# Caching the split weights of the first tile in DRAM and reloading them in the later tiles

A Trainium2 kernel in raw Bass, reviewed for correctness before it was run.

## The reference

~~~python
import jax, jax.numpy as jnp
from jax import lax
import numpy as np
D_MODEL = 1024
BATCH = 1
SEQ = 2048
DEPTH = 1
DEC_BATCH = 8
DEC_SEQ = 8
PAST_LEN = 2048
PAGE_SIZE = 128
CONV_DIM = 1024
CONV_WIDTH = 3
N_HEADS = 8
N_KV_HEADS = 2
HEAD_DIM = 128
ATT_DIM = N_HEADS * HEAD_DIM
N_IDX_HEADS = 8
IDX_DIM = 64
TOPK_MAX = 256
Q_BLOCK = 128
EPS = 1e-6
NEG_INF = -1e30
kernel_name = "gated_conv_dsa_parallel_hybrid_step"
def _proj_sizes():
    return (CONV_DIM, CONV_DIM, CONV_DIM, CONV_DIM,
            ATT_DIM, N_KV_HEADS * HEAD_DIM, N_KV_HEADS * HEAD_DIM,
            N_IDX_HEADS * IDX_DIM, IDX_DIM, N_IDX_HEADS, ATT_DIM,
            D_MODEL, D_MODEL)
def _split_proj(p):
    offs = np.cumsum(np.array(_proj_sizes()))[:-1].tolist()
    return jnp.split(p, offs, axis=-1)
def _rms(x, g):
    xf = x.astype(jnp.float32)
    xf = xf * lax.rsqrt(jnp.mean(xf * xf, axis=-1, keepdims=True) + EPS)
    return xf.astype(x.dtype) * g
def _adaln(x, c, norm_g, w_mod, b_mod):
    mod = jax.nn.silu(c) @ w_mod + b_mod
    shift, scale, gate = jnp.split(mod, 3, axis=-1)
    h = _rms(x, norm_g) * (1 + scale[:, None, :]) + shift[:, None, :]
    return h, gate[:, None, :]
def _short_conv(prev, u, conv_w):
    t = u.shape[1]
    buf = jnp.concatenate([prev.astype(u.dtype), u], axis=1)
    y = conv_w[0] * buf[:, 0:t]
    for j in range(1, CONV_WIDTH):
        y = y + conv_w[j] * buf[:, j:j + t]
    return y, buf[:, -(CONV_WIDTH - 1):]
def _index_scores(qi, wi, kidx):
    s = jnp.einsum('btid,bsd->btis', qi.astype(jnp.float32), kidx.astype(jnp.float32)) * (IDX_DIM ** -0.5)
    w = wi.astype(jnp.float32) * (N_IDX_HEADS ** -0.5)
    return jnp.einsum('btis,bti->bts', jax.nn.relu(s), w)
def _sparse_attend(q, k_sel, v_sel, valid):
    b, t = q.shape[:2]
    qg = q.reshape(b, t, N_KV_HEADS, N_HEADS // N_KV_HEADS, HEAD_DIM).astype(jnp.float32)
    logits = jnp.einsum('btkgd,btnkd->btkgn', qg, k_sel.astype(jnp.float32)) * (HEAD_DIM ** -0.5)
    logits = jnp.where(valid[:, :, None, None, :], logits, NEG_INF)
    p = jax.nn.softmax(logits, axis=-1)
    o = jnp.einsum('btkgn,btnkd->btkgd', p, v_sel.astype(jnp.float32))
    return o.reshape(b, t, ATT_DIM).astype(q.dtype)
def _gather_rows(a, idx):
    return jax.vmap(lambda ab, ib: ab[ib])(a, idx)
def _prompt_attention(q, qi, wi, k, v, kidx):
    b, s = q.shape[:2]
    topk = min(TOPK_MAX, s // 4)
    nb = s // Q_BLOCK
    key_pos = jnp.arange(s)
    def blk(args):
        qb, qib, wib, pos = args
        sc = _index_scores(qib, wib, kidx)
        sc = jnp.where(key_pos[None, None, :] <= pos[None, :, None], sc, NEG_INF)
        _, idx = lax.top_k(sc, topk)
        valid = idx <= pos[None, :, None]
        return _sparse_attend(qb, _gather_rows(k, idx), _gather_rows(v, idx), valid)
    def to_blocks(a):
        return jnp.moveaxis(a.reshape((b, nb, Q_BLOCK) + a.shape[2:]), 1, 0)
    out = lax.map(blk, (to_blocks(q), to_blocks(qi), to_blocks(wi),
                        jnp.arange(s).reshape(nb, Q_BLOCK)))
    return jnp.moveaxis(out, 0, 1).reshape(b, s, ATT_DIM)
def _sample_attention(q, qi, wi, k_new, v_new, kidx_new, pool_k, pool_v, pool_kidx, page_table):
    db, t = q.shape[:2]
    n_pages = page_table.shape[1]
    page = pool_k.shape[1]
    past = n_pages * page
    total = past + t
    topk = min(TOPK_MAX, total // 4)
    kidx_past = pool_kidx[page_table].reshape(db, past, IDX_DIM)
    kidx_all = jnp.concatenate([kidx_past.astype(kidx_new.dtype), kidx_new], axis=1)
    qpos = past + jnp.arange(t)
    sc = _index_scores(qi, wi, kidx_all)
    sc = jnp.where(jnp.arange(total)[None, None, :] <= qpos[None, :, None], sc, NEG_INF)
    _, idx = lax.top_k(sc, topk)
    valid = idx <= qpos[None, :, None]
    in_past = idx < past
    pidx = jnp.minimum(idx, past - 1)
    phys = jax.vmap(lambda pt, i: pt[i])(page_table, pidx // page)
    off = pidx % page
    nidx = jnp.clip(idx - past, 0, t - 1)
    def pick(pool, new):
        old = pool[phys, off]
        cur = _gather_rows(new, nidx)
        return jnp.where(in_past[..., None, None], old.astype(new.dtype), cur)
    return _sparse_attend(q, pick(pool_k, k_new), pick(pool_v, v_new), valid)
def _layer(x, c, conv_prev, attend, norm_g, w_mod, b_mod, w_in, conv_w, q_norm, k_norm, w_pa, w_pb, w_out):
    b, t, _ = x.shape
    h, gate = _adaln(x, c, norm_g, w_mod, b_mod)
    (u_h, u_b, u_c, z_a, q, k, v, qi, ki, wi, z_b, g_a, g_b) = _split_proj(h @ w_in)
    q = _rms(q.reshape(b, t, N_HEADS, HEAD_DIM), q_norm)
    k = _rms(k.reshape(b, t, N_KV_HEADS, HEAD_DIM), k_norm)
    v = v.reshape(b, t, N_KV_HEADS, HEAD_DIM)
    qi = qi.reshape(b, t, N_IDX_HEADS, IDX_DIM)
    conv_out, conv_state = _short_conv(conv_prev, u_c * u_h, conv_w)
    branch_a = (u_b * conv_out) * jax.nn.silu(z_a)
    branch_b = attend(q, qi, wi, k, v, ki) * jax.nn.silu(z_b)
    merged = jax.nn.sigmoid(g_a) * (branch_a @ w_pa) + jax.nn.sigmoid(g_b) * (branch_b @ w_pb)
    y = x + gate * (merged @ w_out)
    return y, k, v, ki, conv_state
def setup_inputs(seed: int = 0) -> dict:
    key = jax.random.key(seed)
    ks = jax.random.split(key, 24)
    f32 = jnp.float32
    n_pages = PAST_LEN // PAGE_SIZE
    n_used = DEC_BATCH * n_pages
    n_phys = n_used + max(1, n_used // 4)
    p_cols = int(sum(_proj_sizes()))
    page_table = jax.random.permutation(ks[0], n_phys)[:n_used].reshape(DEC_BATCH, n_pages).astype(jnp.int32)
    nrm = lambda k, shape, s: jax.random.normal(k, shape, f32) * s
    return {
        "x_prompt": nrm(ks[1], (BATCH, SEQ, D_MODEL), 1.0),
        "x_sample": nrm(ks[2], (DEC_BATCH, DEC_SEQ, D_MODEL), 1.0),
        "c_prompt": nrm(ks[3], (BATCH, D_MODEL), 1.0),
        "c_sample": nrm(ks[4], (DEC_BATCH, D_MODEL), 1.0),
        "cache_k": nrm(ks[5], (DEPTH, n_phys, PAGE_SIZE, N_KV_HEADS, HEAD_DIM), 1.0),
        "cache_v": nrm(ks[6], (DEPTH, n_phys, PAGE_SIZE, N_KV_HEADS, HEAD_DIM), 1.0),
        "cache_kidx": nrm(ks[7], (DEPTH, n_phys, PAGE_SIZE, IDX_DIM), 1.0),
        "state_conv": nrm(ks[8], (DEPTH, DEC_BATCH, CONV_WIDTH - 1, CONV_DIM), 1.0),
        "page_table": page_table,
        "norm_g": 1.0 + nrm(ks[9], (DEPTH, D_MODEL), 0.05),
        "w_mod": nrm(ks[10], (DEPTH, D_MODEL, 3 * D_MODEL), 0.5 * D_MODEL ** -0.5),
        "b_mod": nrm(ks[11], (DEPTH, 3 * D_MODEL), 0.02),
        "w_in": nrm(ks[12], (DEPTH, D_MODEL, p_cols), D_MODEL ** -0.5),
        "conv_w": nrm(ks[13], (DEPTH, CONV_WIDTH, CONV_DIM), CONV_WIDTH ** -0.5),
        "q_norm": 1.0 + nrm(ks[14], (DEPTH, HEAD_DIM), 0.05),
        "k_norm": 1.0 + nrm(ks[15], (DEPTH, HEAD_DIM), 0.05),
        "w_proj_a": nrm(ks[16], (DEPTH, CONV_DIM, D_MODEL), CONV_DIM ** -0.5),
        "w_proj_b": nrm(ks[17], (DEPTH, ATT_DIM, D_MODEL), ATT_DIM ** -0.5),
        "w_out": nrm(ks[18], (DEPTH, D_MODEL, D_MODEL), D_MODEL ** -0.5),
    }
def reference(x_prompt, x_sample, c_prompt, c_sample, cache_k, cache_v, cache_kidx, state_conv, page_table,
              norm_g, w_mod, b_mod, w_in, conv_w, q_norm, k_norm, w_proj_a, w_proj_b, w_out):
    yp, ys = x_prompt, x_sample
    kp, vp, kip, cp = [], [], [], []
    kss, vss, kis, css = [], [], [], []
    for l in range(DEPTH):
        wl = (norm_g[l], w_mod[l], b_mod[l], w_in[l], conv_w[l], q_norm[l], k_norm[l],
              w_proj_a[l], w_proj_b[l], w_out[l])
        prev0 = jnp.zeros((yp.shape[0], CONV_WIDTH - 1, CONV_DIM), yp.dtype)
        yp, k1, v1, ki1, c1 = _layer(yp, c_prompt, prev0, _prompt_attention, *wl)
        kp.append(k1); vp.append(v1); kip.append(ki1); cp.append(c1)
        pk, pv, pki = cache_k[l], cache_v[l], cache_kidx[l]
        def attend_s(q, qi, wi, k, v, ki, pk=pk, pv=pv, pki=pki):
            return _sample_attention(q, qi, wi, k, v, ki, pk, pv, pki, page_table)
        ys, k2, v2, ki2, c2 = _layer(ys, c_sample, state_conv[l], attend_s, *wl)
        kss.append(k2); vss.append(v2); kis.append(ki2); css.append(c2)
    return (yp, ys, jnp.stack(kp), jnp.stack(vp), jnp.stack(kip), jnp.stack(cp),
            jnp.stack(kss), jnp.stack(vss), jnp.stack(kis), jnp.stack(css))
_drawn_inputs = setup_inputs
def setup_inputs(seed=0):
    import zlib
    import numpy as np
    out = dict(_drawn_inputs(seed))
    spreads = {}
    factors = {'cache_k': 6.474, 'cache_v': 5.188, 'cache_kidx': 5.534, 'q_norm': 8.0}
    for name, (base, spread) in spreads.items():
        noise = np.random.default_rng([zlib.crc32(name.encode()), seed]).standard_normal(out[name].shape)
        drawn = base * np.exp(spread * noise) if base else spread * noise
        out[name] = __import__('jax').numpy.asarray(drawn.astype(out[name].dtype))
    for name, factor in factors.items():
        out[name] = (out[name] * factor).astype(out[name].dtype)
    return out
~~~

## The kernel before

This version passed the check below.

Parts that the change does not touch are left out, as marked.

~~~python
from contextlib import ExitStack
import numpy as np
import concourse.bass as bass
from concourse import mybir
F32, F32R = mybir.dt.float32, mybir.dt.float32r
BF16, F16 = mybir.dt.bfloat16, mybir.dt.float16
U32, I32 = mybir.dt.uint32, mybir.dt.int32
ALU = mybir.AluOpType
ACT = mybir.ActivationFunctionType
AX_X = mybir.AxisListType.X
P = 128
D = 1024
SEQ = 2048
NSEQ, NNEW = 8, 8
PAGE = 128
NPAGES = 16
PAST = NPAGES * PAGE
RUN = PAST // P
PER_PAGE = PAGE // RUN
HEADS, KV, HD = 8, 2, 128
IH, ID = 8, 64
TOPK = 256
EPS = 1e-6
NEG = -1e30
TILE = 512
TILES = SEQ // TILE
BLOCKS = TILE // P
KC = D // P
NS = NSEQ * NNEW
STEPS = 28
ACT_COPIES = 3
LATE_COPIES = SEQ // (2 * P)
SIZES = [("uh", 1024), ("ub", 1024), ("uc", 1024), ("za", 1024), ("q", 1024), ("k", 256), ("v", 256),
         ("qi", 512), ("ki", 64), ("wi", 8), ("zb", 1024), ("ga", 1024), ("gb", 1024)]
OFFSET = {}
_at = 0
for _name, _size in SIZES:
    OFFSET[_name] = _at
    _at += _size
PROJ_A = [("ki", 0)] + [("k", h) for h in range(KV)] + [("v", h) for h in range(KV)] \
    + [("q", h) for h in range(HEADS)] + [("qi", i) for i in range(IH // 2)]
PROJ_B = [(n, f) for f in range(KC) for n in ("uh", "uc", "ub", "za")] \
    + [(n, f) for f in range(KC) for n in ("ga", "pa")] \
    + [("gb", f) for f in range(KC)] + [("zb", f) for f in range(KC)]
OUT_B = [("pb", f) for f in range(KC)]
OUT_Y = [("wo", f) for f in range(KC)]
GEMMS = [(t, n, f) for t in range(TILES) for n, f in PROJ_A + PROJ_B + OUT_B + OUT_Y]
def parts(t):
    return ("P", "S") if t == 0 else ("P",)
PRODUCTS = [(j, p) for j, (t, n, f) in enumerate(GEMMS) for p in parts(t)]
PBANK = {jp: i % 4 for i, jp in enumerate(PRODUCTS)}
class Signal:
    def __init__(self, sem, values, known, by=1):
        self.sem, self.values, self.known, self.by, self.n = sem, values, known, by, 0
    def mark(self, *event):
        self.n += self.by
        self.values[event] = self.n
        return self.sem, self.by
    def at(self, *event):
        return self.sem, self.values[event] if self.known else 1
    def end(self):
        return self.sem, max(self.values.values(), default=1)
def program(nc, ins, outs, plan):
    known = bool(plan)
    ctx = ExitStack()
    def signal(name, by=1):
        return Signal(ctx.enter_context(nc.semaphore(name)), plan.setdefault(name, {}), known, by)
    banks = plan.setdefault("banks", {})
    def bank(*key):
        return banks[key] if known else 4
    base = (nc.sbuf_base + 63) // 64 * 64
    cursor = [base]
# ... lines 73 to 84 left out
    KT = at("KT", [P, KV, SEQ], F32, rKT)
    V = at("V", [P, SEQ // P, KV * HD], F32, rV)
    KIH = at("KIH", [P, SEQ], F32R, rKH)
    KIL = at("KIL", [P, SEQ], F32R, rKL)
    HTH = at("HTH", [P, KC, TILE], F32R, rH)
    HTL = at("HTL", [P, KC, TILE], F32R, rH + 16384)
    LP = at("LP", [P, 2, 2, SEQ], F32, rH)
    BBH = at("BBH", [P, KC, TILE], F32R, rH)
    BBL = at("BBL", [P, KC, TILE], F32R, rH + 16384)
    WR = [at(f"WR{i}", [P, KC, P], F32, rW + 8192 * i) for i in range(3)]
    WLH = [at(f"WLH{i}", [P, 2, KC, P], F32R, rW + 8192 * i) for i in range(3)]
    WL, WH = ([a[:, part] for a in WLH] for part in range(2))
    XN = at("XN", [P, BLOCKS, D], F32, rB)
    SQ = [at(f"SQ{i}", [P, TILE], F32, rB + 2048 * i) for i in range(2)]
    RS = [at(f"RS{i}", [P, TILE], F32, rB + 2048 * (2 + i)) for i in range(2)]
    QO = [at(f"QO{i}", [P, TILE], F32, rB + 2048 * (4 + i)) for i in range(2)]
    KO = at("KO", [P, BLOCKS, P], F32, rB + 2048 * 6)
    KIO = at("KIO", [P, BLOCKS, ID], F32, rB + 2048 * 7)
    AS = at("AS", [P, 8, TILE], F32, rB + 16384)
    BAH = at("BAH", [P, KC, TILE], F32R, rB)
    BAL = at("BAL", [P, KC, TILE], F32R, rB + 16384)
    SZB = at("SZB", [P, KC, TILE], F32, rB)
    GB = at("GB", [P, KC, TILE], F32, rB + 16384)
    KLOW = at("KLOW", [P, KV, SEQ], F32R, rKT)
    KHIGH = at("KHIGH", [P, KV, SEQ], F32R, rB + 16384)
    XR = [at(f"XR{i}", [P, BLOCKS, P], F32, rB + 16384 + 2048 * i) for i in range(2)]
    YO = [at(f"YO{i}", [P, BLOCKS, P], F32, rB + 20480 + 2048 * i) for i in range(2)]
    QI = at("QI", [P, IH, TILE], F32R, rM)
    BB = at("BB", [P, HEADS, TILE], F32, rM)
    SC = at("SC", [P, BLOCKS, SEQ], F32, rS)
    MGH = at("MGH", [P, KC, TILE], F32R, rS)
    MGL = at("MGL", [P, KC, TILE], F32R, rS + 16384)
    MW = [at(f"MW{i}", [P, KC, P], F32, rS + 4096 * i) for i in range(8)]
    U = own("U", [P, TILE + 2])
    rT = region(5 * 2048)
    T = [at(f"T{i}", [P, TILE], F32, rT + 2048 * i) for i in range(5)]
    QU = [at(f"QU{i}", [P, 2, P], F32, rT + 3 * 2048 + 2048 * i) for i in range(2)]
    QLOW = [at(f"QLOW{i}", [P, 2, P], F32R, rT + 3 * 2048 + 2048 * i) for i in range(2)]
    QHIGH = [at(f"QHIGH{i}", [P, 2, P], F32R, rT + 3 * 2048 + 1024 + 2048 * i) for i in range(2)]
    rJ = region(4224)
    JUNK = at("JUNK", [P, PAST + NS], BF16, rJ)
    RB = [at(f"RB{i}", [P, 256], F32, rJ + 1024 * i) for i in range(2)]
    DG = [at(f"DG{i}", [P, 256], F32, rJ + 2048 + 1024 * i) for i in range(2)]
    GT = own("GT", [P, TILE], F16)
    BD = own("BD", [P, TILE], F16)
    ident = own("ident", [P, P])
    ones = own("ones", [P, P])
    COL = own("COL", [P, 58])
    MOD = own("MOD", [P, 24, 9])
    AM = own("AM", [P, KC, 9])
    WI = own("WI", [P, BLOCKS, IH])
    HALO = own("HALO", [P, KC, 2])
    SMALL = own("SMALL", [P, 96])
    PFX = own("PFX", [P, TILE])
    MROW = [PFX, T[1]]
# ... lines 140 to 142 left out
    EPSC = small(20, 1)
    LO, HI, MID, CNT, NEED, ABS = (small(24 + 6 * i, 5) for i in range(6))
    PM = small(60, 16).rearrange("p (u h c) -> p u h c", u=2, h=2)
    NM = small(76, 4).rearrange("p (u h) -> p u h", u=2)
    SUM = small(80, 4).rearrange("p (u h) -> p u h", u=2)
    RIN = small(84, 4).rearrange("p (u h) -> p u h", u=2)
    GE = own("GE", [P, 5], U32)
    LT = own("LT", [P, 5], U32)
# ... lines 151 to 175 left out
    CO = at("CO", [2, D], F32, rM + 12288)
# ... lines 177 to 180 left out
    PAIR = at("PAIR", [P, NS], F32, free_k[9] + 1536)
# ... lines 182 to 197 left out
    ROWS = at("ROWS", [58, P], F32, rT)
    C9 = at("C9", [9, D], F32, rM + 4096)
    ST16 = at("ST16", [2 * NSEQ, D], F32, rM + 8192)
    SCT = at("SCT", [P, KC, 9], F32, rM + 12288)
    TABLE = own("TABLE", [P, NSEQ], I32)
    PIECE = own("PIECE", [P, 1], I32)
    TABLEF = own("TABLEF", [P, NSEQ])
    PIECEF = own("PIECEF", [P, 1])
    ROW = own("ROW", [P, NSEQ], U32)
    ps = [ctx.enter_context(nc.psum_tensor(f"ps{i}", [P, TILE], F32)) for i in range(8)]
    rows_in = signal("rows_in", 16)
    mw_in = [signal(f"mw_in{i}", 16) for i in range(8)]
    x_in, xs_in = signal("x_in", 16), signal("xs_in", 16)
    biased, conv_t, conv_store, constants_v, xs_mod = (
        signal(n) for n in ("biased", "conv_t", "conv_store", "constants_v", "xs_mod"))
    abs_values = plan.setdefault("abs_values", {})
    PAIRS = range(NSEQ // 2)
    PAGE_USES = [(what, 2 * u + e) for u in PAIRS for what in "kv" for e in range(2)]
    page_slot = lambda *use: PAGE_USES.index(use) % 3
    KEY_GROUPS = [(e, kv, c) for e in range(2) for kv in range(KV) for c in range(4)]
    first_row = lambda e, kv: 64 * e + 32 * kv
    by_slot = lambda row: row.rearrange("t (q i) -> t i q", i=RUN)
    SAMPLE_ITEMS = NSEQ * 4 // 2
    sample_groups = lambda i: [divmod(n, 4) for n in (2 * i, 2 * i + 1)] if 0 <= i < SAMPLE_ITEMS else []
    AFTER_PAGES = range(len(PROJ_A) + len(PROJ_B), len(PROJ_A) + len(PROJ_B) + 3)
    w_in_ = [signal(f"w_in{i}", 16) for i in range(3)]
    q_in = [signal(f"q_in{i}", 16) for i in range(2)]
    ma_in = [signal(f"ma_in{i}", 16) for i in range(2)]
    xr_in = [signal(f"xr_in{i}", 16) for i in range(2)]
    table_in, table_row, piece, kx_dup = signal("table_in", 16), signal("table_row"), signal("piece"), signal("kx_dup")
    kx_in = [signal(f"kx_in{i}", 16) for i in range(2)]
    pg_in = [signal(f"pg_in{i}", 16) for i in range(3)]
    q_out = [signal(f"q_out{i}", 16) for i in range(2)]
    ma_out = [signal(f"ma_out{i}", 16) for i in range(2)]
    y_out = [signal(f"y_out{i}", 16) for i in range(2)]
    k_out, ki_out, v_out, s_out = (signal(n, 16) for n in ("k_out", "ki_out", "v_out", "s_out"))
    constants = signal("constants")
    dve_step, pool_step, act_step = signal("dve_step"), signal("pool_step"), signal("act_step")
    silu_c, prep_t, prep_c = signal("silu_c"), signal("prep_t"), signal("prep_c")
    mod_mm, mod_row, mod_t, mod_ready = signal("mod_mm"), signal("mod_row"), signal("mod_t"), signal("mod_ready")
    sumsq, var, root_x, xnorm = (signal(n) for n in ("sumsq", "var", "root_x", "xnorm"))
    x_t, x_mod, h_high, h_ready = (signal(n) for n in ("x_t", "x_mod", "h_high", "h_ready"))
    w_high, w_split = signal("w_high"), signal("w_split")
    product, evac = signal("product"), signal("evac")
    s_parts, s_parts_copy = signal("s_parts"), signal("s_parts_copy")
    aux_done, root, kt_ready, w8_ready, a_done = (
        signal(n) for n in ("aux_done", "root", "kt_ready", "w8_ready", "a_done"))
    idx_done, relu, scored, causal, mask = (signal(n) for n in ("idx_done", "relu", "scored", "causal", "mask"))
    kx_t, kx_high, kx_split, s_idx, s_sum, s_score_t = (
        signal(n) for n in ("kx_t", "kx_high", "kx_split", "s_idx", "s_sum", "s_score_t"))
    u_ready, taps, conv, ba_high, ba_ready, gate_mul = (
        signal(n) for n in ("u_ready", "taps", "conv", "ba_high", "ba_ready", "gate_mul"))
    qk, logits, row_max, expd, diag, p_t, p_copy, p_copy_a, pv, rb, rb_copy, attn, attn_z = (
        signal(n) for n in ("qk", "logits", "row_max", "expd", "diag", "p_t", "p_copy", "p_copy_a", "pv", "rb",
                            "rb_copy", "attn", "attn_z"))
    k_high, k_split, k_whole = (signal(n) for n in ("k_high", "k_split", "k_whole"))
    q_high, q_split = signal("q_high"), signal("q_split")
    gb_out, gb_in = signal("gb_out", 16), [signal(f"gb_in{i}", 16) for i in range(2)]
    bb_high, bb_low_pool, bb_low_dve = signal("bb_high"), signal("bb_low_pool"), signal("bb_low_dve")
    bb_ready_at = lambda t, k, p: (bb_low_dve if p == "P" and k % 2 else bb_low_pool).at(t, k if p == "P" else 0, p)
    merged, mg_ready = signal("merged"), signal("mg_ready")
    gated, y_t, y_sum = signal("gated"), signal("y_t"), signal("y_sum")
    s_bx, s_bx_copy, s_kt, s_kt_copy, s_qk, s_logits, s_exp, s_pt, s_pt_copy, s_scaled, s_pv, s_turned, s_attn, s_attn_z = (
        signal(n) for n in ("s_bx", "s_bx_copy", "s_kt", "s_kt_copy", "s_qk", "s_logits", "s_exp", "s_pt",
                            "s_pt_copy", "s_scaled", "s_pv", "s_turned", "s_attn", "s_attn_z"))
    q_scratch = nc.dram_tensor("q_scratch", [TILES, P, HEADS, TILE], F32).ap()
    gb_scratch = nc.dram_tensor("gb_scratch", [TILES, KC, P, TILE], F32).ap()
    ma_scratch = nc.dram_tensor("ma_scratch", [TILES, KC, P, TILE], F32).ap()
    def width(i):
        return (i + 1) * P
    def pieces(w):
        return [(c, min(TILE, w - c)) for c in range(0, w, TILE)]
    def weights(t, n, f):
        if n in ("pa", "pb", "wo"):
            src, col = ins[{"pa": "w_proj_a", "pb": "w_proj_b", "wo": "w_out"}[n]], f * P
        else:
            src, col = ins["w_in"], OFFSET[n] + f * P
        return src[0].rearrange("(k p) n -> p k n", p=P)[:, :, col:col + P]
    key_quarter = lambda t, f: (f // 4, slice(f % 4 * (t + 1) * P, (f % 4 + 1) * (t + 1) * P))
    key_quarters = lambda n, f: {1: [0, 1], 2: [2, 3], 3: [4], 4: [5], 5: [6], 6: [7]}.get(f, []) if n == "zb" else []
    UNITS = [(b, pr) for b in range(BLOCKS) for pr in range(HEADS // 2)]
    PT_USES = [(t, u, c) for t in range(TILES) for u, (b, pr) in enumerate(UNITS) for c in range((BLOCKS * t + b + 2) // 2)]
    PT_NUMBER = {use: n for n, use in enumerate(PT_USES)}
    p_use = lambda *use: PT_NUMBER[use]
    p_slot = lambda *use: PT_NUMBER[use] % 3
    on_act = lambda t, u, c: c < (LATE_COPIES if late_runs(t, u) else ACT_COPIES)
    p_copied = lambda t, u, c: (p_copy_a if on_act(t, u, c) else p_copy).at(t, u, c)
    def p_free(engine, t, u, c):
        before = p_use(t, u, c) - 3
        if before >= 0 and PT_USES[before][0] == t:
            engine.wait_ge(*pv.at(*PT_USES[before]))
    scores = lambda t: SC0 if t == 0 else SC
    late_blocks = lambda t: (2, 3) if t == TILES - 1 else ()
    late_runs = lambda t, u: [(b, r) for b in late_blocks(t) for r in range(4) if u == 4 * (b - 2) + r]
    index_blocks = lambda t: [b for b in range(BLOCKS) if width(BLOCKS * t + b) > TOPK]
    NORMED = [i for i, (n, f) in enumerate(PROJ_A) if n in ("k", "q")]
    s3 = lambda ap: ap.rearrange("p (s t) -> p s t", s=NSEQ)
    last_part = lambda t: parts(t)[-1]
    block = ctx.enter_context(nc.Block())
    @block.sync
    def _(sp):
        def load_w(j):
            if j >= len(GEMMS):
                return
            if j >= 3:
                sp.wait_ge(*product.at(j - 3, last_part(GEMMS[j - 3][0])))
            sp.dma_start(WR[j % 3][:, :, :], weights(*GEMMS[j])).then_inc(*w_in_[j % 3].mark(j))
        def load_mw(f):
            if f >= 8:
                sp.wait_ge(*mod_mm.at(f - 8))
            sp.dma_start(MW[f % 8][:, :, :], ins["w_mod"][0].rearrange("(k p) n -> p k n", p=P)[:, :, f * P:f * P + P]
                         ).then_inc(*mw_in[f % 8].mark(f))
        def load_x(t):
            if t:
                sp.wait_ge(*attn_z.at(t - 1, UNITS[-1]))
            sp.dma_start(XN[:, :, :], ins["x_prompt"][0, t * TILE:(t + 1) * TILE].rearrange("(b p) d -> p b d", p=P)
                         ).then_inc(*x_in.mark(t, "P"))
            if t == 0:
                sp.dma_start(sXN[:, :], ins["x_sample"].rearrange("s t d -> (s t) d")).then_inc(*x_in.mark(t, "S"))
        def row(name):
            a = ins[name]
            return a.rearrange("a (k p) -> (a k) p", p=P)
        for a, n, src in ((0, 8, row("norm_g")), (8, 24, row("b_mod")),
                          (32, 24, ins["conv_w"][0].rearrange("w (k p) -> (w k) p", p=P)),
                          (56, 1, ins["q_norm"]), (57, 1, ins["k_norm"])):
            sp.dma_start(ROWS[a:a + n, :], src).then_inc(*rows_in.mark(a))
        sp.dma_start(C9[0:1, :], ins["c_prompt"]).then_inc(*rows_in.mark("c0"))
        sp.dma_start(C9[1:9, :], ins["c_sample"]).then_inc(*rows_in.mark("c1"))
        sp.dma_start(ST16[:, :], ins["state_conv"][0].rearrange("s w d -> (s w) d")).then_inc(*rows_in.mark("all"))
        for f in range(8):
            load_mw(f)
# ... lines 329 to 361 left out
                sp.wait_ge(*a_done.at(t, i, "S"))
                sp.dma_start(outs["kidx_sample"][0].rearrange("s t d -> (s t) d"), sKIO[:, :]).then_inc(*s_out.mark(n))
        def load_q(t, u):
            b, pr = UNITS[u]
            if u >= 2:
                sp.wait_ge(*qk.at(t, u - 2))
            elif u == 0:
                sp.wait_ge(*gate_mul.at(t, KC - 1, "P"))
                sp.wait_ge(*ma_out[0].at(t, KC - 2))
                sp.wait_ge(*ma_out[1].at(t, KC - 1))
                sp.wait_ge(*q_out[0].at(t, 6))
                sp.wait_ge(*q_out[1].at(t, 7))
                if t == 0:
                    sp.wait_ge(*s_pv.at(PAIRS[-1], 1))
            sp.dma_start(QU[u % 2][:, :, :], q_scratch[t, :, 2 * pr:2 * pr + 2, b * P:(b + 1) * P]
                         ).then_inc(*q_in[u % 2].mark(t, u))
        def load_gate(t, f):
            sp.dma_start(GB[:, f, :], gb_scratch[t, f]).then_inc(*gb_in[f % 2].mark(t, f))
        def store_y(t, f):
            sp.wait_ge(*y_sum.at(t, f, "P"))
            sp.dma_start(outs["y_prompt"][0, t * TILE:(t + 1) * TILE, f * P:(f + 1) * P].rearrange("(b p) d -> p b d", p=P),
                         YO[f % 2][:, :, :]).then_inc(*y_out[f % 2].mark(t, f))
        for t in range(TILES):
            first = t * (len(GEMMS) // TILES)
            for i in range(len(PROJ_A)):
                load_w(first + i + 3)
                if i >= 3:
                    store_a(t, i - 3)
            for i in range(len(PROJ_A) - 3, len(PROJ_A)):
                store_a(t, i)
            for i in range(len(PROJ_B)):
                j = first + len(PROJ_A) + i
                if j + 3 not in AFTER_PAGES:
                    load_w(j + 3)
                if t and i == len(PROJ_B) - 4:
                    load_q(t, 0)
                    load_q(t, 1)
                n, f = GEMMS[j - 2][1:]
                if n == "pa":
                    sp.wait_ge(*gate_mul.at(t, f, "P"))
                    sp.dma_start(ma_scratch[t, f], T[3 + f % 2][:, :]).then_inc(*ma_out[f % 2].mark(t, f))
                n, f = GEMMS[j - 1][1:]
                if n == "gb":
                    sp.wait_ge(*evac.at(j - 1, "P"))
                    sp.dma_start(gb_scratch[t, f], GB[:, f, :]).then_inc(*gb_out.mark(t, f))
            for u in range(len(UNITS)):
                if u >= 2 or t == 0:
                    load_q(t, u)
                if (t, u) == (0, 1):
                    sp.wait_ge(*s_turned.at(PAIRS[-1]))
                    for j in AFTER_PAGES:
                        load_w(j)
            sp.wait_ge(*(k_whole.at(t) if t + 1 < TILES else qk.at(t, len(UNITS) - 1)))
            load_gate(t, 0)
            load_gate(t, 1)
            if t + 1 < TILES:
                load_x(t + 1)
            j = first + len(PROJ_A) + len(PROJ_B)
            for f in range(KC):
                if f >= 2:
                    sp.wait_ge(*merged.at(t, f - 2, "P"))
                else:
                    sp.wait_ge(*pv.at(t, len(UNITS) - 1))
                    sp.wait_ge(*ma_out[f].at(t, KC - 2 + f))
                sp.dma_start(T[1 + f % 2][:, :], ma_scratch[t, f]).then_inc(*ma_in[f % 2].mark(t, f))
                if f >= 2:
                    load_gate(t, f)
                load_w(j + f + 3)
            for f in range(KC):
                if f >= 2:
                    sp.wait_ge(*y_sum.at(t, f - 2, "P"))
                else:
                    sp.wait_ge(*merged.at(t, KC - 1, "P"))
                sp.dma_start(XR[f % 2][:, :, :], ins["x_prompt"][0, t * TILE:(t + 1) * TILE, f * P:(f + 1) * P]
                             .rearrange("(b p) d -> p b d", p=P)).then_inc(*xr_in[f % 2].mark(t, f))
                if t == 0 and f == 0:
                    sp.wait_ge(*bb_ready_at(t, KC - 1, "P"))
                    sp.dma_start(sXR[:, :], ins["x_sample"].rearrange("s t d -> (s t) d")).then_inc(*xs_in.mark())
                load_w(j + KC + f + 3)
                if f >= 2:
                    store_y(t, f - 2)
            for f in range(KC - 2, KC):
                store_y(t, f)
            if t == 0:
                sp.wait_ge(*y_sum.at(t, KC - 1, "S"))
                sp.dma_start(outs["y_sample"].rearrange("s t d -> (s t) d"), sYO[:, :]).then_inc(*s_out.mark("y"))
                sp.wait_ge(*conv_store.at("S"))
                sp.dma_start(outs["conv_sample"][0].rearrange("s w d -> (s w) d"), sCO[:, :]).then_inc(*s_out.mark("conv"))
        sp.wait_ge(*conv_store.at("P"))
        sp.dma_start(outs["conv_prompt"][0, 0], CO[:, :]).then_inc(*s_out.mark("last"))
        for sig in (*q_out, *ma_out, *y_out, k_out, ki_out, v_out, s_out):
            sp.wait_ge(*sig.end())
    @block.scalar
    def _(act):
        def link(ins_):
            ins_.then_inc(*act_step.mark(act_step.n))
            act.wait_ge(act_step.sem, act_step.n)
        def split_high(j):
            if j < len(GEMMS):
                act.wait_ge(*w_in_[j % 3].at(j))
                act.activation(WH[j % 3][:, :, :], WR[j % 3][:, :, :], ACT.Copy).then_inc(*w_high.mark(j))
        act.wait_ge(*rows_in.at("all"))
        act.activation(C9[:, :], C9[:, :], ACT.Silu).then_inc(*silu_c.mark())
        def norm(t):
            act.wait_ge(*x_in.at(t, last_part(t)))
            for b in range(BLOCKS - 1):
                link(act.activation(JUNK[:, 0:D], XN[:, b, :], ACT.Square, accum_out=SS[:, b:b + 1]))
            b = BLOCKS - 1
            act.activation(JUNK[:, 0:D], XN[:, b, :], ACT.Square, accum_out=SS[:, b:b + 1]).then_inc(*sumsq.mark(t, "P"))
            if t == 0:
                act.wait_ge(*sumsq.at(t, "P"))
                act.activation(JUNK[0:NS, 0:D], sXN[:, :], ACT.Square, accum_out=NEED[0:NS, 0:1]).then_inc(*sumsq.mark(t, "S"))
            for p in parts(t):
                v, r, n = (SV, RT, P) if p == "P" else (NEED[:, 1:2], NEED[:, 2:3], NS)
                act.wait_ge(*var.at(t, p))
                act.activation(r[0:n], v[0:n], ACT.Sqrt).then_inc(*root_x.mark(t, p))
        def modulate(t):
            if t == 0:
                act.wait_ge(*mod_ready.at("AM"))
            for k in range(KC):
                act.wait_ge(*x_t.at(t, k))
                if k >= 2:
                    act.wait_ge(*h_ready.at(t, k - 2, "P"))
# ... lines 485 to 515 left out
        def root_a(t, i):
            if i not in NORMED:
                return
            q = NORMED.index(i)
# ... lines 520 to 631 left out
        def masks(t):
            for b in index_blocks(t):
                if b not in late_blocks(t):
                    block_mask(t, b)
            if t == 0:
# ... lines 637 to 672 left out
        def attend(t):
            for u in range(len(UNITS) + 1):
# ... lines 675 to 690 left out
                if t == 0 and u in (4, 5):
                    split_high(AFTER_PAGES[u - 4])
                if u < len(UNITS):
                    n = BLOCKS * t + UNITS[u][0] + 1
# ... lines 695 to 739 left out
        modulate(0)
        for t in range(TILES):
            j = len(GEMMS) // TILES * t
            for i in range(len(PROJ_A)):
                split_high(j + 2)
# ... lines 745 to 752 left out
            for i in range(len(PROJ_B)):
                if t and i == len(PROJ_B) - 1:
                    query_high(t, 0)
                    query_high(t, 1)
                if j + 2 not in AFTER_PAGES:
                    split_high(j + 2)
                n, f = PROJ_B[i]
# ... lines 760 to 780 left out
            for f in range(KC):
                split_high(j + 2)
                evac_c(t, "pb", f, j)
                if f == 4 and t + 1 < TILES:
                    norm(t + 1)
                j += 1
            if t + 1 < TILES:
                modulate(t + 1)
            for f in range(KC):
# ... lines 790 to 802 left out
    def _(pe):
# ... lines 804 to 848 left out
                turn_modulation(g - 1)
        turn_modulation(3)
        freed[4] = prep_c.at("rows")
        freed[5] = prep_c.at("c")
        freed[6] = prep_c.at("state")
        freed[7] = mod_ready.at("AM")
        def turn_x(t):
            pe.wait_ge(*xnorm.at(t, last_part(t)))
            for k in range(KC):
                b = aux("x_t", t, k)
                for blk in range(BLOCKS):
                    ins_ = turn(ps[b][:, blk * P:(blk + 1) * P], XN[:, blk, k * P:(k + 1) * P])
                ins_.then_inc(*x_t.mark(t, k))
                freed[b] = x_mod.at(t, k)
            if t == 0:
                b = aux("x_t", t, "S")
                for k in range(KC):
                    ins_ = turn(ps[b][:, k * NS:(k + 1) * NS], sXN[:, k * P:(k + 1) * P])
                ins_.then_inc(*x_t.mark(t, "S"))
                freed[b] = xs_mod.at()
        def operand_ready(t, n, k, p):
            return bb_ready_at(t, k, p) if n == "pb" else {"pa": ba_ready, "wo": mg_ready}[n].at(t, k, p)
        def products(j):
            t, n, f = GEMMS[j]
            pe.wait_ge(*w_split.at(j))
            if t == 0:
                operand = {"pa": sBA, "pb": sBB2, "wo": sMG}.get(n, sHT)
                b = aux("parts", j)
                for k in range(KC):
                    if (n, f) == PROJ_A[0]:
                        pe.wait_ge(*h_ready.at(t, "S"))
                    elif f == 0 and n in ("pa", "pb", "wo"):
                        pe.wait_ge(*operand_ready(t, n, k, "S"))
                    ins_ = mm(ps[b][:, 0:2 * P], operand[:, k, :], WLH[j % 3][:, :, k, :], k == 0, k == KC - 1)
                ins_.then_inc(*s_parts.mark(j))
                freed[b] = s_parts_copy.at(j)
            hi, lo = {"pa": (BAH, BAL), "pb": (BBH, BBL), "wo": (MGH, MGL)}.get(n, (HTH, HTL))
            b = PBANK[j, "P"]
            claim(b)
            for k in range(KC):
                if (n, f) == PROJ_A[0]:
                    pe.wait_ge(*h_ready.at(t, k, "P"))
                elif f == 0 and n in ("pa", "pb", "wo"):
                    pe.wait_ge(*operand_ready(t, n, k, "P"))
                out = ps[b][:, :]
                mm(out, WH[j % 3][:, k, :], hi[:, k, :], k == 0, False)
                mm(out, WH[j % 3][:, k, :], lo[:, k, :], False, False)
                ins_ = mm(out, WL[j % 3][:, k, :], hi[:, k, :], False, k == KC - 1)
            ins_.then_inc(*product.mark(j, "P"))
# ... lines 898 to 1144 left out
        freed[3] = mod_ready.at("gate")
        for t in range(TILES):
            j = len(GEMMS) // TILES * t
            for i in range(len(PROJ_A)):
                products(j)
# ... lines 1150 to 1168 left out
            for f in range(KC):
                products(j)
                j += 1
            if t + 1 < TILES:
                turn_x(t + 1)
            for f in range(KC):
# ... lines 1175 to 1178 left out
            turn_y(t, KC - 1, j - 1)
            if t in (0, TILES - 1):
                p, src, n = ("S", sUK[:, :, :, :].rearrange("p k s w -> p k (s w)"), 16) if t == 0 else ("P", HALO[:, :, :], 2)
                for h in range(2):
# ... lines 1183 to 1188 left out
    def _(dve):
# ... lines 1190 to 1243 left out
        def modulate(t):
            for k in range(KC):
                dve.wait_ge(*x_mod.at(t, k))
                if t and k == 0:
                    dve.wait_ge(*product.at(len(GEMMS) // TILES * t - KC - 1, last_part(t - 1)))
                dve.tensor_copy(HTH[:, k, :], T[3 + k % 2][:, :]).then_inc(*h_high.mark(t, k, "P"))
            if t == 0:
                dve.wait_ge(*x_t.at(t, "S"))
                v4 = lambda ap: ap.rearrange("p (k s t) -> p k s t", k=KC, s=NSEQ)
                tmp = v4(T[0][:, :])
                bc = lambda ap: ap[:, :, 1:9].unsqueeze(3).to_broadcast([P, KC, NSEQ, NNEW])
                link(dve.tensor_tensor(tmp, v4(ps[bank("x_t", t, "S")][:, :]), bc(AM), ALU.mult))
                dve.tensor_tensor(tmp, tmp, bc(MOD[:, 0:8, :]), ALU.add).then_inc(*xs_mod.mark())
                dve.wait_ge(*xs_mod.at())
                dve.tensor_copy(sHTH[:, :, :], T[0][:, :].rearrange("p (k t) -> p k t", k=KC)).then_inc(*h_high.mark(t, "S"))
        def item_a(t, i, j):
            n, f = PROJ_A[i]
            for p in parts(t):
# ... lines 1262 to 1265 left out
                if n == "ki":
                    dve.wait_ge(*evac.at(j, p))
                    hi, lo = (KIH, KIL) if prompt else (sKIH, sKIL)
                    cols = [slice(t * TILE, (t + 1) * TILE)] if prompt else [slice(0, NS), slice(NS, 2 * NS)]
                    if not prompt:
                        dve.tensor_copy(sW8[:, :], src[ID:ID + IH, :]).then_inc(*w8_ready.mark(t, p))
                    for c in cols:
# ... lines 1273 to 1357 left out
        def sample_index():
# ... lines 1359 to 1377 left out
            dve.wait_ge(*s_sum.at(NSEQ - 1, 3))
            v4 = lambda ap: ap.rearrange("p (h s t) -> p h s t", h=IH, s=NSEQ)
            link(dve.tensor_scalar(PFX[:, :], ps[bank("snew")][:, :], 0.0, None, ALU.max))
            link(dve.tensor_tensor(v4(PFX[:, :]), v4(PFX[:, :]), sWR[:, :, :, :].rearrange("p s h t -> p h s t"), ALU.mult))
            dve.tensor_reduce(sST[0:NS, NPAGES, :], PFX[0:NS, :].rearrange("p (h t) -> p t h", h=IH), AX_X, ALU.add
                              ).then_inc(*s_sum.mark("new"))
        def select(t):
# ... lines 1385 to 1418 left out
            for row, n, c, name in rows:
                if name not in late_blocks(t):
                    for r in range(len(pieces(row.shape[1]))):
                        choose(t, row, n, c, name, r)
# ... lines 1423 to 1484 left out
        def attend(t):
            dve.wait_ge(*gate_mul.at(t, KC - 1, "P"))
            dve.wait_ge(*product.at(len(GEMMS) // TILES * t + len(PROJ_A) + len(PROJ_B) - 1, last_part(t)))
            mask_logits(t, 0)
            for u in range(len(UNITS)):
# ... lines 1490 to 1561 left out
        dve.tensor_tensor(MOD[:, 16:24, :], ps[3][:, 144:216].rearrange("p (f c) -> p f c", c=9),
                          COL[:, 24:32].unsqueeze(2).to_broadcast([P, 8, 9]), ALU.add).then_inc(*mod_ready.mark("gate"))
        for t in range(TILES):
            j = len(GEMMS) // TILES * t
            for i in range(len(PROJ_A)):
                item_a(t, i, j)
# ... lines 1568 to 1578 left out
            for f in range(KC):
                merge(t, f, j)
                if f == 4 and t + 1 < TILES:
                    norm(t + 1)
                j += 1
            if t + 1 < TILES:
                modulate(t + 1)
            for f in range(KC):
                if t == 0:
                    gate_sample(f, j)
                if f:
                    residual(t, f - 1)
                j += 1
            residual(t, KC - 1)
    @block.gpsimd
    def _(pool):
        def link(ins_):
            ins_.then_inc(*pool_step.mark(pool_step.n))
            pool.wait_ge(pool_step.sem, pool_step.n)
        link(pool.memset(ident[:, :], 0.0))
        pool.affine_select(out=ident[:, :], in_=ident[:, :], compare_op=ALU.not_equal, fill=1.0, base=0,
                           pattern=[[-1, P]], channel_multiplier=1).then_inc(*constants.mark("ident"))
        pool.memset(EPSC, EPS)
        pool.iota(PIECE[:, :], [[0, 1]], base=0, channel_multiplier=1).then_inc(*piece.mark())
        pool.memset(ones[:, :], 1.0).then_inc(*constants.mark("all"))
        def split_low(j):
            if j < len(GEMMS):
                pool.wait_ge(*w_high.at(j))
                pool.tensor_tensor(WL[j % 3][:, :, :], WR[j % 3][:, :, :], WH[j % 3][:, :, :].bitcast(F32), ALU.subtract
                                   ).then_inc(*w_split.mark(j))
        def gather(out, cache, s, sig):
            rows = cache.rearrange("n (c r) d -> (n c) (r d)", c=PER_PAGE)
            pool.indirect_dma_start(out, None, rows, bass.IndirectOffsetOnAxis(ap=ROW[:, s:s + 1], axis=0)).then_inc(*sig)
        def gather_index_keys(s):
            if s == 0:
                pool.wait_ge(*table_row.at())
                pool.wait_ge(*mod_mm.at(23))
            if s >= 2:
                pool.wait_ge(*kx_dup.at(s - 2))
            gather(sKR[s % 2][:, :, :].rearrange("p i d -> p (i d)"), ins["cache_kidx"][0], s, kx_in[s % 2].mark(s))
        def gather_pages(n):
            what, s = PAGE_USES[n]
            if n < 3:
                pool.wait_ge(*product.at(AFTER_PAGES[0] - 1, "S"))
            else:
                before, q = PAGE_USES[n - 3]
                pool.wait_ge(*(s_kt.at(q // 2, 8 * (q % 2) + 7) if before == "k" else s_pv.at(q // 2, q % 2)))
            gather(sPG[n % 3][:, :, :].rearrange("p i d -> p (i d)"), ins["cache_" + what][0].rearrange("n p h d -> n p (h d)"),
                   s, pg_in[n % 3].mark(what, s))
        def h_low(t):
            for k in range(KC):
# ... lines 1630 to 1731 left out
        gather_index_keys(1)
        for t in range(TILES):
            j = len(GEMMS) // TILES * t
            for i in range(len(PROJ_A)):
                split_low(j + 2)
                j += 1
            for i in range(len(PROJ_B)):
                if t and i == len(PROJ_B) - 1:
                    query_low(t, 0)
                    query_low(t, 1)
                if j + 2 not in AFTER_PAGES:
                    split_low(j + 2)
                if t == 0 and i % 2 and i // 2 + 2 < NSEQ:
# ... lines 1745 to 1769 left out
            for u in range(len(UNITS)):
                if u + 2 < len(UNITS):
                    query_low(t, u + 2)
                if t == 0 and u in (4, 5):
                    split_low(AFTER_PAGES[u - 4])
                if u:
                    attn_gate(t, u - 1)
                if u == len(UNITS) - 2 and t + 1 < TILES:
                    whole_keys(t)
            if t == 0:
# ... lines 1780 to 1785 left out
            for f in range(KC):
                split_low(j + 2)
                merge_low(t, f)
                j += 1
            if t + 1 < TILES:
                h_low(t + 1)
            for f in range(KC):
# ... lines 1793 to 1795 left out
_INS = ["x_prompt", "x_sample", "c_prompt", "c_sample", "cache_k", "cache_v", "cache_kidx", "state_conv", "page_table",
        "norm_g", "w_mod", "b_mod", "w_in", "conv_w", "q_norm", "k_norm", "w_proj_a", "w_proj_b", "w_out"]
_OUTS = [("y_prompt", (1, SEQ, D)), ("y_sample", (NSEQ, NNEW, D)), ("k_prompt", (1, 1, SEQ, KV, HD)),
         ("v_prompt", (1, 1, SEQ, KV, HD)), ("kidx_prompt", (1, 1, SEQ, ID)), ("conv_prompt", (1, 1, 2, D)),
         ("k_sample", (1, NSEQ, NNEW, KV, HD)), ("v_sample", (1, NSEQ, NNEW, KV, HD)), ("kidx_sample", (1, NSEQ, NNEW, ID)),
         ("conv_sample", (1, NSEQ, 2, D))]
def declare(nc, arrays):
    ins = {n: nc.dram_tensor("in_" + n, a.shape, mybir.dt.from_np(a.dtype), kind="ExternalInput").ap() for n, a in arrays.items()}
    outs = {n: nc.dram_tensor("out_" + n, shape, F32, kind="ExternalOutput").ap() for n, shape in _OUTS}
# ... lines 1805 to 1817 left out
~~~

## The change

Every tile uses the same 97 weight panels, and until now each tile loaded them again and split them again into high and low float32r parts on ScalarE and GpSimd. The change splits them only in tile 0, writes each finished pair `WLH[j % 3]` to a DRAM tensor `w_scratch`, and in tiles 1 to 3 loads the pair straight into the ring. TensorE then waits for the load instead of the split, which frees ScalarE and GpSimd in three of the four tiles. New semaphores `w_out` order each store before its slot is loaded again and before its panel is read back.

~~~diff
--- before.py
+++ after.py
@@ -44,8 +44,9 @@
     + [("gb", f) for f in range(KC)] + [("zb", f) for f in range(KC)]
 OUT_B = [("pb", f) for f in range(KC)]
 OUT_Y = [("wo", f) for f in range(KC)]
 GEMMS = [(t, n, f) for t in range(TILES) for n, f in PROJ_A + PROJ_B + OUT_B + OUT_Y]
+WEIGHTS = len(GEMMS) // TILES
 def parts(t):
     return ("P", "S") if t == 0 else ("P",)
 PRODUCTS = [(j, p) for j, (t, n, f) in enumerate(GEMMS) for p in parts(t)]
 PBANK = {jp: i % 4 for i, jp in enumerate(PRODUCTS)}
@@ -220,8 +221,9 @@
     SAMPLE_ITEMS = NSEQ * 4 // 2
     sample_groups = lambda i: [divmod(n, 4) for n in (2 * i, 2 * i + 1)] if 0 <= i < SAMPLE_ITEMS else []
     AFTER_PAGES = range(len(PROJ_A) + len(PROJ_B), len(PROJ_A) + len(PROJ_B) + 3)
     w_in_ = [signal(f"w_in{i}", 16) for i in range(3)]
+    w_out = [signal(f"w_out{i}", 16) for i in range(3)]
     q_in = [signal(f"q_in{i}", 16) for i in range(2)]
     ma_in = [signal(f"ma_in{i}", 16) for i in range(2)]
     xr_in = [signal(f"xr_in{i}", 16) for i in range(2)]
     table_in, table_row, piece, kx_dup = signal("table_in", 16), signal("table_row"), signal("piece"), signal("kx_dup")
@@ -262,8 +264,9 @@
                             "s_pt_copy", "s_scaled", "s_pv", "s_turned", "s_attn", "s_attn_z"))
     q_scratch = nc.dram_tensor("q_scratch", [TILES, P, HEADS, TILE], F32).ap()
     gb_scratch = nc.dram_tensor("gb_scratch", [TILES, KC, P, TILE], F32).ap()
     ma_scratch = nc.dram_tensor("ma_scratch", [TILES, KC, P, TILE], F32).ap()
+    w_scratch = nc.dram_tensor("w_scratch", [WEIGHTS, P, 2 * KC * P], F32).ap()
     def width(i):
         return (i + 1) * P
     def pieces(w):
         return [(c, min(TILE, w - c)) for c in range(0, w, TILE)]
@@ -300,9 +303,23 @@
             if j >= len(GEMMS):
                 return
             if j >= 3:
                 sp.wait_ge(*product.at(j - 3, last_part(GEMMS[j - 3][0])))
-            sp.dma_start(WR[j % 3][:, :, :], weights(*GEMMS[j])).then_inc(*w_in_[j % 3].mark(j))
+                if j - 3 < WEIGHTS:
+                    sp.wait_ge(*w_out[j % 3].at(j - 3))
+            if j < WEIGHTS:
+                sp.dma_start(WR[j % 3][:, :, :], weights(*GEMMS[j])).then_inc(*w_in_[j % 3].mark(j))
+            else:
+                i = j % WEIGHTS
+                if j < 2 * WEIGHTS:
+                    sp.wait_ge(*w_out[i % 3].at(i))
+                sp.dma_start(WLH[j % 3][:, :, :, :].bitcast(F32).rearrange("p l k n -> p (l k n)"), w_scratch[i]
+                             ).then_inc(*w_in_[j % 3].mark(j))
+        def store_w(j):
+            if j < WEIGHTS:
+                sp.wait_ge(*w_split.at(j))
+                sp.dma_start(w_scratch[j], WLH[j % 3][:, :, :, :].bitcast(F32).rearrange("p l k n -> p (l k n)")
+                             ).then_inc(*w_out[j % 3].mark(j))
         def load_mw(f):
             if f >= 8:
                 sp.wait_ge(*mod_mm.at(f - 8))
             sp.dma_start(MW[f % 8][:, :, :], ins["w_mod"][0].rearrange("(k p) n -> p k n", p=P)[:, :, f * P:f * P + P]
@@ -382,18 +399,24 @@
             sp.dma_start(outs["y_prompt"][0, t * TILE:(t + 1) * TILE, f * P:(f + 1) * P].rearrange("(b p) d -> p b d", p=P),
                          YO[f % 2][:, :, :]).then_inc(*y_out[f % 2].mark(t, f))
         for t in range(TILES):
             first = t * (len(GEMMS) // TILES)
+            if t == 0:
+                store_w(0)
+                store_w(1)
             for i in range(len(PROJ_A)):
                 load_w(first + i + 3)
+                store_w(first + i + 2)
                 if i >= 3:
                     store_a(t, i - 3)
             for i in range(len(PROJ_A) - 3, len(PROJ_A)):
                 store_a(t, i)
             for i in range(len(PROJ_B)):
                 j = first + len(PROJ_A) + i
                 if j + 3 not in AFTER_PAGES:
                     load_w(j + 3)
+                if j + 2 not in AFTER_PAGES:
+                    store_w(j + 2)
                 if t and i == len(PROJ_B) - 4:
                     load_q(t, 0)
                     load_q(t, 1)
                 n, f = GEMMS[j - 2][1:]
@@ -410,8 +433,11 @@
                 if (t, u) == (0, 1):
                     sp.wait_ge(*s_turned.at(PAIRS[-1]))
                     for j in AFTER_PAGES:
                         load_w(j)
+            if t == 0:
+                store_w(AFTER_PAGES[0])
+                store_w(AFTER_PAGES[1])
             sp.wait_ge(*(k_whole.at(t) if t + 1 < TILES else qk.at(t, len(UNITS) - 1)))
             load_gate(t, 0)
             load_gate(t, 1)
             if t + 1 < TILES:
@@ -426,8 +452,9 @@
                 sp.dma_start(T[1 + f % 2][:, :], ma_scratch[t, f]).then_inc(*ma_in[f % 2].mark(t, f))
                 if f >= 2:
                     load_gate(t, f)
                 load_w(j + f + 3)
+                store_w(j + f + 2)
             for f in range(KC):
                 if f >= 2:
                     sp.wait_ge(*y_sum.at(t, f - 2, "P"))
                 else:
@@ -437,8 +464,9 @@
                 if t == 0 and f == 0:
                     sp.wait_ge(*bb_ready_at(t, KC - 1, "P"))
                     sp.dma_start(sXR[:, :], ins["x_sample"].rearrange("s t d -> (s t) d")).then_inc(*xs_in.mark())
                 load_w(j + KC + f + 3)
+                store_w(j + KC + f + 2)
                 if f >= 2:
                     store_y(t, f - 2)
             for f in range(KC - 2, KC):
                 store_y(t, f)
@@ -456,9 +484,9 @@
         def link(ins_):
             ins_.then_inc(*act_step.mark(act_step.n))
             act.wait_ge(act_step.sem, act_step.n)
         def split_high(j):
-            if j < len(GEMMS):
+            if j < WEIGHTS:
                 act.wait_ge(*w_in_[j % 3].at(j))
                 act.activation(WH[j % 3][:, :, :], WR[j % 3][:, :, :], ACT.Copy).then_inc(*w_high.mark(j))
         act.wait_ge(*rows_in.at("all"))
         act.activation(C9[:, :], C9[:, :], ACT.Silu).then_inc(*silu_c.mark())
@@ -869,9 +897,9 @@
         def operand_ready(t, n, k, p):
             return bb_ready_at(t, k, p) if n == "pb" else {"pa": ba_ready, "wo": mg_ready}[n].at(t, k, p)
         def products(j):
             t, n, f = GEMMS[j]
-            pe.wait_ge(*w_split.at(j))
+            pe.wait_ge(*(w_split.at(j) if t == 0 else w_in_[j % 3].at(j)))
             if t == 0:
                 operand = {"pa": sBA, "pb": sBB2, "wo": sMG}.get(n, sHT)
                 b = aux("parts", j)
                 for k in range(KC):
@@ -1601,9 +1629,9 @@
         pool.memset(EPSC, EPS)
         pool.iota(PIECE[:, :], [[0, 1]], base=0, channel_multiplier=1).then_inc(*piece.mark())
         pool.memset(ones[:, :], 1.0).then_inc(*constants.mark("all"))
         def split_low(j):
-            if j < len(GEMMS):
+            if j < WEIGHTS:
                 pool.wait_ge(*w_high.at(j))
                 pool.tensor_tensor(WL[j % 3][:, :, :], WR[j % 3][:, :, :], WH[j % 3][:, :, :].bitcast(F32), ALU.subtract
                                    ).then_inc(*w_split.mark(j))
         def gather(out, cache, s, sig):
~~~

## The check

The check is the build for the chip, then a run in the instruction-level simulator with its race detector on. The run must end, and the outputs must be finite and agree with the reference within bounds. The ways it can end:

A. it passes
B. a data race: two accesses to the same memory (SBUF, PSUM or DRAM) that nothing orders, a PSUM bank conflict among them
C. a semaphore race: a wait that different increments can meet, or an increment or clear that is not ordered with a wait and can change what the wait sees
D. deadlock or hang: instructions wait on each other for ever, whether the build finds the cycle, the simulator stops, or the run times out
E. NaN or inf turns up in an output or on the way
F. wrong values: finite, but they differ from the reference by more than the check allows
G. a read of memory that was never written or still holds another tile's data, or an access out of bounds
H. the build refuses the kernel: no space, an operand or instruction that the hardware rules do not allow, or a check of the builder such as low-precision accumulation
I. the chip stops the program with an error

## The review, before the run

**Counts.** `PROJ_A` has 17 items, `PROJ_B` 64, and `OUT_B` and `OUT_Y` 8 each, so `WEIGHTS` is 97 and `AFTER_PAGES` is 81, 82, 83. Since 97 % 3 = 1, a panel sits in a different slot in tile 1. The code respects that: the reload waits `w_out[i % 3].at(i)` and writes slot `j % 3`.

**DRAM read after write.** Each `w_scratch[i]` is stored once. SP waits for that store before the first reload (`if j < 2 * WEIGHTS`), and later reloads follow on SP. Safe.

**Ring reuse through `load_w`.** The slot's readers are now PE and the store. `load_w(j)` waits for `product.at(j - 3, ...)` and `w_out[j % 3].at(j - 3)`. The store is issued earlier in SP order: `store_w(i)` runs in trip i-2 and `load_w(i + 3)` in trip i. One store per slot is in flight, so each `w_out` value has one meaning. Safe.

**Ring reuse by the page gathers (least trusted).** Nothing is loaded into the ring for 81 to 83 until `sp.wait_ge(*s_turned.at(PAIRS[-1]))`. The name `AFTER_PAGES` and that deferral say that sample-attention page data occupies the weight ring in between. The allocation of `sPG` is left out, but each slot holds 16 x 256 floats, 16 KiB per partition, and the three deferred loads have no other visible reason.

The first three gathers wait only for `product.at(AFTER_PAGES[0] - 1, "S")`, that is, product 80. That sufficed when PE was the last reader of the slots. Now `store_w(78)`, `store_w(79)` and `store_w(80)` also read slots 0, 1 and 2.

- `store_w(80)` is issued at trip j = 78, after `w_split.at(80)`.
- The only waits on `w_out` for 78, 79 and 80 in tile 0's ring reuse are in `load_w(81)`, `load_w(82)` and `load_w(83)`, which come after the pages are finished.
- GpSimd and PE never wait on `w_out`. PE and the store are both released by `w_split`, so product 80 says nothing about the store of its own panel.
- SP issues the stores and GpSimd issues the gathers. The Trainium skill's page "DMA: Bandwidth & Descriptors" says that only the full completion count orders DMAs; a shared engine or queue does not.

The store probably finishes first, since two further products run before product 80 ends. That is timing, not an edge. A happens-before detector should report the DMA read of `WLH` against the gather's write. Any other sample buffer placed in the ring could have the same hole.

**Deadlock.** SP now waits for `w_split` in most tile 0 trips. Trip i of `PROJ_A` needs ScalarE and GpSimd to have started their trip i, and only then issues `store_a(t, i - 3)`. This is safe if ScalarE's trip i-1 does not need `store_a(i - 3)`. The split is first in ScalarE's trip, and `QO` alternates two buffers, so a root taken one trip late fits. Part of that code is left out.

In `PROJ_B`, the gate store at trip 56 precedes the `key_quarters` work, which starts at trip 57. The stores for 81 and 82 follow all `load_q` calls, while their splits come at u = 4 and 5. `store_w(83)` matches the split in `OUT_B` trip 0. No cycle found.

**Lost transitive order.** In tiles 1 to 3, PE no longer learns of ScalarE and GpSimd progress through `w_split`. Visible consumers have their own waits (`ba_ready`, `h_ready`, bank claims). Some risk remains in hidden parts.

**Semaphores and space.** The visible list is about 134 signals, and three more stay below the 256 on the core, of which some are reserved. `WLH` keeps its size.

**Shapes and dtypes.** Both DMA sides are [128, 2048] float32 through `bitcast(F32)`, so there is no cast on SP. The reload writes a float32r matmul operand as float32. The bits were already rounded, so numerics are unchanged, but a builder check on the producer's dtype could object.

**Uninitialised reads.** Both halves are written before `w_split`, and every panel is stored. Safe.

Chances: A 0.12, B 0.66, C 0.02, D 0.07, E 0.01, F 0.02, G 0.02, H 0.07, I 0.01.

Forecast: B.

## The result

The version failed with a data race.

~~~text
RaceCondition: Single-core race (core 0)
WRITE(sPG2_183) without proper synchronization with prior op READ(WLH1_62) that updates w_out1 to 432, but this WRITE only waited on w_out1 >= 416. Both are SDMA packets (numbered per (queue, engine) ring, over the whole run, in the order their producers registered them): prior is packets on HWDGE queue of SP (qSPDynamicHW) engines 0,1,2,3,4,5,6,7,8,9,10,11,12,13,14,15 (#234 on engine 0); current is packets on SWDGE queue 0 (qPoolDynamic) engines 0,1,2,3,4,5,6,7,8,9,10,11,12,13,14,15 (#10 on engine 0): different DMA queues, and nothing but a waited semaphore orders packets across queues. Remed [cut]
Prior Instruction I-719 :  SP DMACopy wait:S[w_split]>=80 out=[dt.float32@w_scratch_set+20709376:[[2048, 128], [1, 2048]]] in=[dt.float32@WLH1_62_set:[[2048, 128], [1, 2048]]] queue=qSPDynamicHW mode=Copy oob_is_err=True cce_op=AluOpType.bypass single_packet=False ant_dge_precooked=True  update:S[w_out1]+=16
Current Instruction I-33067 :  PL DMACopy out=[dt.float32@sPG2_183_set:[[4096, 128], [1, 4096]]] in=[dt.float32@in_cache_v_set:[[4096, 1280], [1, 4096]], dt.uint32@ROW_197_set:[[8, 128], [1, 1]], R[Pool_last_index_33065]] queue=qPoolDynamic mode=Copy oob_is_err=True cce_op=AluOpType.bypass single_packet=False ant_dge_precooked=False  update:S[pg_in2]+=16
~~~

## The repair

A later version passed the same check. Against the failing version:

~~~diff
--- before.py
+++ after.py
@@ -672,18 +672,21 @@
         def sample_attention():
             sample_mask(0)
             for u in PAIRS:
                 for m, (e, kv, c) in enumerate(KEY_GROUPS):
                     act.wait_ge(*s_kt.at(u, m))
                     if m >= 4:
                         act.wait_ge(*s_qk.at(u, m - 4))
                     elif u:
                         act.wait_ge(*s_qk.at(u - 1, 12 + m))
+                    elif m == 0:
+                        for j in range(AFTER_PAGES[0] - 3, AFTER_PAGES[0]):
+                            act.wait_ge(*w_out[j % 3].at(j))
                     act.activation(sKPT[:, c * TILE:(c + 1) * TILE], ps[5 + m % 2][:, :], ACT.Copy).then_inc(*s_kt_copy.mark(u, m))
                 act.wait_ge(*s_logits.at(u))
                 act.activation(sL[:, :], sL[:, :], ACT.Exp, bias=NM[:, 0, 0:1], accum_out=SUM[:, 0, 0:1]).then_inc(*s_exp.mark(u))
                 for c in range(5):
                     act.wait_ge(*s_pt.at(u, c))
                     if c < 4:
                         ins_ = act.activation(sPT[:, 4 * c:4 * c + 4, :], ps[5 + c % 2][:, :].rearrange("p (a b) -> p a b", a=4), ACT.Copy)
                     else:
                         ins_ = act.activation(sPTN[:, :], ps[5][0:NS, 0:P], ACT.Copy)
@@ -1642,18 +1645,20 @@
                 pool.wait_ge(*table_row.at())
                 pool.wait_ge(*mod_mm.at(23))
             if s >= 2:
                 pool.wait_ge(*kx_dup.at(s - 2))
             gather(sKR[s % 2][:, :, :].rearrange("p i d -> p (i d)"), ins["cache_kidx"][0], s, kx_in[s % 2].mark(s))
         def gather_pages(n):
             what, s = PAGE_USES[n]
             if n < 3:
                 pool.wait_ge(*product.at(AFTER_PAGES[0] - 1, "S"))
+                for j in range(AFTER_PAGES[0] - 3, AFTER_PAGES[0]):
+                    pool.wait_ge(*w_out[j % 3].at(j))
             else:
                 before, q = PAGE_USES[n - 3]
                 pool.wait_ge(*(s_kt.at(q // 2, 8 * (q % 2) + 7) if before == "k" else s_pv.at(q // 2, q % 2)))
             gather(sPG[n % 3][:, :, :].rearrange("p i d -> p (i d)"), ins["cache_" + what][0].rearrange("n p h d -> n p (h d)"),
                    s, pg_in[n % 3].mark(what, s))
         def h_low(t):
             for k in range(KC):
                 pool.wait_ge(*h_high.at(t, k, "P"))
                 pool.tensor_tensor(HTL[:, k, :], T[3 + k % 2][:, :], HTH[:, k, :].bitcast(F32), ALU.subtract
~~~

## Which parts matter

Each of these was run through the same check:

- only the part of the repair at lines 681 to 681 (from `act.activation(sKPT[:, c * TILE:(c + 1) * TILE], ps[5 + m % 2][:, :], `) of the failing version: failed with a data race, as before
- only the part of the repair at lines 1651 to 1651 (from `else:`) of the failing version: passed the check

## Why

**What the tool matched.** The prior access is a store of a split panel. Each panel of `w_scratch` has 128 x 2048 = 262144 elements, and 20709376 / 262144 = 79, so it is `store_w(79)`. It waits for `w_split` >= 80, the 80th split, and reads slot 79 % 3 = 1, which is `WLH1`. Slot 1 stores panels 1, 4, ..., 79. That is 27 stores, so this one brings `w_out1` to 27 x 16 = 432.

The later access is a gather on GpSimd that writes `sPG2` from `cache_v`. The `ROW` operand is printed without an offset, which fits s = 0. In `PAGE_USES`, ("v", 0) is n = 2, so it takes the first branch of `gather_pages`:

`pool.wait_ge(*product.at(AFTER_PAGES[0] - 1, "S"))`

That is product 80. The race report also shows that `sPG2` and `WLH1` share bytes.

**Why nothing orders them.** Before the change, product 80 was enough. PE was the last reader of the ring, and its products run in order. The change adds a reader:

`sp.dma_start(w_scratch[j], WLH[j % 3]...`

The store and the products of a panel are both released by `w_split`, and PE never waits on `w_out`. Product 80 therefore says nothing about whether the store of panel 79 has finished.

The 416 in the message fits this. `load_w(79)` waits for `w_out[1].at(76)`, and panel 76 is the 26th store of slot 1: 26 x 16 = 416. That knowledge reaches GpSimd through `w_in_`, `split_high` and `w_high`. The next wait in slot 1, for 432, is in `load_w(82)`. SP issues that only after `s_turned.at(PAIRS[-1])`, when the pages are finished.

**The repair.** The lines that remove the fault are in `gather_pages`. Under `n < 3`, GpSimd now waits for `w_out[j % 3].at(j)` with j = 78, 79 and 80, which is 432 on each of the three semaphores. Run alone, these lines passed.

This is a cure, because GpSimd now waits for the full completion count of the reads it overwrites. Each value has one meaning. Slot 1's next load waits for the store of panel 79, and its next store is panel 82, after the pages.

The lines in `sample_attention`, before the write of `sKPT`, do not remove this race. Alone they failed with a data race, as before. They hold back ScalarE, while the gather is issued by GpSimd and does not wait for that point. With the `gather_pages` lines in place, the check does not need them.

**Not settled.** The placement of `sPG0`, `sPG1` and `sKPT` is left out. Three page slots of 16 KiB come to 48 KiB against a ring of 24 KiB, so not all of them can lie within it. One pair was reported, and waiting for only `w_out1` was not run. The text of the race in the run with only the ScalarE lines is not printed.

## On a chip

The hazard is real on a chip: the Trainium skill's page "DMA: Bandwidth & Descriptors" says that only a waited completion count orders DMAs, and here nothing waits. If the gather overtook the store, cached values of `cache_v` would go into `w_scratch[79]`, and tiles 1 to 3 would use them as weights for `zb`, f = 6, giving finite wrong outputs without an error. How often the store would in fact be late is not shown; two further products stand between the split of panel 79 and the gather's release.

## The review in hindsight

The forecast B was right, and so was the place. The deciding step was to list the readers of the ring again after the change and compare them with the wait that guards each writer: "That sufficed when PE was the last reader of the slots." It was closed by two checks on the visible code: "GpSimd and PE never wait on `w_out`", and the only waits in tile 0 for the stores of panels 78 to 80 stand in `load_w(81)` to `load_w(83)`, after the pages.

The overlap was inferred from the name `AFTER_PAGES` and the deferred loads, because the allocation of `sPG` is left out. The report confirmed it for `sPG2` and `WLH1`.

One small flaw: the review worked out 16 KiB for each page slot but did not set three of them against the ring of 3 x 8 KiB. That sum shows that 48 KiB cannot all lie in 24 KiB, so the hole need not apply to each of the first three gathers.

## What to carry to other kernels

When a change gives a buffer a new asynchronous reader, such as a store to DRAM, list every writer of those bytes, including buffers of other names laid over the same addresses. A wait on the old last reader does not cover the new one when both are released by the same signal and nothing else orders the new one before the old. Each writer on another queue or engine than the new reader needs, on its own engine, a path that shows the new reader complete, such as one from its full completion count; a wait placed on another engine, after the write has been issued, does not help.
